# A change to a kernel

A Trainium2 kernel in Tile for eight cores. Each change is traced through the code before it is run; then its result is given, and at the end why.

## The inputs

From the reference program:

~~~python
D_MODEL = 2048
BATCH = 1
SEQ = 512
DEPTH = 2
GRID_W = 64
CTX_LEN = 256
EPS = 1e-6
CHUNK = 128
A_WIDTH = D_MODEL // 2
A_GROUPS = 8
A_GROUP_DIM = A_WIDTH // A_GROUPS
B_HEADS = 8
B_QK_DIM = 64
B_V_DIM = 2 * B_QK_DIM
B_QK_WIDTH = B_HEADS * 2 * B_QK_DIM
B_WIDTH = B_HEADS * B_V_DIM
Q_BLOCK = 128
ROPE_BASE = 10000.0
C_WIDTH = D_MODEL
C_CONV_W = 31
C_PAD = (C_CONV_W - 1) // 2
A_U_END = A_WIDTH
A_V_END = A_U_END + A_WIDTH
A_G_END = A_V_END + A_WIDTH
B_Q_END = A_G_END + B_QK_WIDTH
B_K_END = B_Q_END + B_QK_WIDTH
B_V_END = B_K_END + B_WIDTH
EVEN_IN = B_V_END + B_WIDTH
EVEN_MIX = A_WIDTH + B_WIDTH
ODD_IN = 3 * C_WIDTH
N_EVEN = (DEPTH + 1) // 2
N_ODD = DEPTH // 2
kernel_name = "hybrid_gmlp_diffattn_conformer_prefix_dit"
_first_inputs = setup_float32
~~~

The reference program's inputs, by name, type and shape, before any split over the cores:

~~~text
x: bfloat16 [1, 512, 2048]
c: bfloat16 [1, 2048]
ctx: bfloat16 [1, 256, 2048]
c_ctx: bfloat16 [2048]
e_norm_g: bfloat16 [1, 2048]
e_ada_w: bfloat16 [1, 2048, 6144]
e_ada_b: bfloat16 [1, 6144]
e_w_in: bfloat16 [1, 2048, 7168]
e_a_vnorm_g: bfloat16 [1, 1024]
e_a_ws: bfloat16 [1, 8, 128, 128]
e_a_bs: bfloat16 [1, 8, 128]
e_b_qnorm_g: bfloat16 [1, 64]
e_b_knorm_g: bfloat16 [1, 64]
e_b_lambda: bfloat16 [1, 4, 64]
e_b_onorm_g: bfloat16 [1, 128]
e_w_out: bfloat16 [1, 2048, 2048]
o_norm_g: bfloat16 [1, 2048]
o_ada_w: bfloat16 [1, 2048, 6144]
o_ada_b: bfloat16 [1, 6144]
o_w_in: bfloat16 [1, 2048, 6144]
o_dw_w: bfloat16 [1, 31, 2048]
o_dw_b: bfloat16 [1, 2048]
o_ln_g: bfloat16 [1, 2048]
o_ln_b: bfloat16 [1, 2048]
o_w_out: bfloat16 [1, 2048, 2048]
~~~

## The kernel

This version passes the check below. Parts that the changes do not touch are left out, as marked.

~~~python
import numpy as np
from concourse import bass, mybir
from concourse.bass_primitives import MemoryType
from concourse.libnrt import PhysicalAddress
from concourse.replica_groups import get_dma_mask_from_physical, logical_to_physical_core_id
AF = mybir.ActivationFunctionType
OP = mybir.AluOpType
AX = mybir.AxisListType
BF, F32, F16, I32 = mybir.dt.bfloat16, mybir.dt.float32, mybir.dt.float16, mybir.dt.int32
ALL = ("core_a", "core_b", "hbm")
ENG = {mybir.EngineType.PE, mybir.EngineType.Activation, mybir.EngineType.DVE, mybir.EngineType.Pool, mybir.EngineType.SP}
P = 128
# ... lines 13 to 37 left out
def kernel(tc, ins, outs):
    nc = tc.nc
    out = outs[0]
    V, S, T, G = nc.vector, nc.scalar, nc.tensor, nc.gpsimd
# ... lines 42 to 49 left out
    ):
        def psB(name):
            return ps.tile([P, 2, 512], F32, name=name, tag="B", bufs=2)
        def psS(name, dt=F32):
            n = 512 if dt == F32 else 1024
            return ps.tile([P, n], dt, name=name, tag="s", bufs=4)
# ... lines 56 to 86 left out
        ada_load(1)
        sync.dma_start(out=se[0:2, :], in_=row2(ins["e_norm_g"]))
        ada_b(se, ins["e_ada_b"], 2)
        sync.dma_start(out=xr[0], in_=xv[0])
        w0a_load(0)
        rb = cst.tile([P, 640], BF, name="rb")
        nc.gpsimd.memset(rb[:], 0.0)
        w0s = ins["e_w_in"][0].rearrange("(t p) (s c) -> s p t c", p=P, s=7)
        w0b = big.tile([P, 3, 16, P], BF, name="w0b", tag="w0b")
        sb = cst.tile([P, P], BF, name="sb")
        V.memset(sb[:], 0.0)
        rope = cst.tile([P, 4, 2, 64], F32, name="rope")
        wsr = cst.tile([P, P], BF, name="wsr")
        small = [
            (rb[0:1, 0:64], ins["e_b_qnorm_g"][:, :]),
            (rb[0:1, 64:128], ins["e_b_knorm_g"][:, :]),
            (rb[0:1, 128:384], ins["e_b_lambda"].rearrange("a b c -> a (b c)")),
            (sb[23:24, :], ins["e_b_onorm_g"][:, :]),
            (rb[0:1, 512:640], ins["e_a_bs"].rearrange("a b c -> a (b c)")),
            (rope[:].rearrange("p a b c -> p (a b c)"), rope_d[:, :]),
            (wsr[:], ins["e_a_ws"][0, 0]),
            (sb[8:10, :], row2(ins["o_norm_g"])),
            (sb[16:18, :], row2(ins["o_ln_g"])),
            (sb[18:20, :], row2(ins["o_ln_b"])),
            (sb[20:22, :], row2(ins["o_dw_b"])),
            (sb[22:23, :], ins["e_a_vnorm_g"][:, :]),
            (sb[32:94, :], ins["o_dw_w"][0].rearrange("k (j c) -> (k j) c", c=P)),
        ]
        xo = big.tile([P, 4, 256], BF, name="xo")
        wo0 = big.tile([P, 16, 256], BF, name="wo0")
        gt_ = cst.tile([P, 8], F32, name="gt_")
        def loads_main():
            for t in range(1, 16):
                if t < 4:
                    sync.dma_start(out=xr[t], in_=xv[t])
                w0a_load(t)
                if t == 4:
                    for i in range(2):
                        sync.dma_start(out=xr[4 + i], in_=cv_[i])
                if t == 5:
                    ada_load(0)
                if t >= 6 and small:
                    d, sr = small.pop(0)
                    sync.dma_start(out=d, in_=sr)
            for s in (1, 0, 2):
                sync.dma_start(out=w0b[:, s], in_=w0s[s][:, :, hd])
            for d, sr in small:
                sync.dma_start(out=d, in_=sr)
            ada_b(sb, ins["o_ada_b"], 10)
            sync.dma_start(out=ada[:, 2], in_=adav[2][:, :, own])
        def after(tile, c):
            sync.dma_start(out=gt_[:, c:c + 1], in_=tile[:, 0:1])
        a0m = [ex.tile([P, 4], F32, name=f"a0m{s}") for s in range(2)]
        a0g = [ex.tile([P, 8, 4], F32, name=f"a0g{s}") for s in range(2)]
        st0m = ex.tile([P, 4], F32, name="st0m")
        st0g = ex.tile([P, 8, 4], F32, name="st0g")
        yam = ex.tile([P, 512], BF, name="yam")
        yag = ex.tile([P, 8, 512], BF, name="yag")
        HS = (slice(0, 256), slice(256, 512))
        YS = (slice(0, 256), slice(256, 384), slice(384, 512))
        YQ = ((0, 1), (2,), (3,))
        ybm = [ex.tile([P, q.stop - q.start], BF, name=f"ybm{q.start}") for q in YS]
        ybt = ex.tile([P, 4096], BF, name="ybt")
        ybg = [ybt[:, 8 * q.start:8 * q.stop].rearrange("p (r f) -> p r f", r=8) for q in YS]
        st1m = ex.tile([P, 4], F32, name="st1m")
        st1g = ex.tile([P, 8, 4], F32, name="st1g")
        XN = (258, 256)
        x1m = [[ex.tile([P, XN[h]], BF, name=f"x1m{h}{j}") for j in range(2)] for h in range(2)]
        x1t_ = ex.tile([P, 16 * (XN[0] + XN[1])], BF, name="x1t_")
        x1o = (0, 16 * XN[0])
        x1g = [[x1t_[:, x1o[h] + 8 * XN[h] * j:x1o[h] + 8 * XN[h] * (j + 1)].rearrange("p (r f) -> p r f", r=8) for j in range(2)]
               for h in range(2)]
        st2m = ex.tile([P, 8], F32, name="st2m")
        st2g = ex.tile([P, 8, 8], F32, name="st2g")
        y2m_ = ex.tile([P, 1024], BF, name="y2m_")
        y2m = [y2m_[:, 256 * i:256 * i + 256] for i in range(4)]
        y2v = [yag[:].rearrange("p r f -> p (r f)").rearrange("p (i r f) -> p i r f", i=2, r=8),
               ybt[:].rearrange("p (i r f) -> p i r f", i=2, r=8)]
        y2g = [y2v[i // 2][:, i % 2] for i in range(4)]
        ogv = x1t_[:, 0:8192].rearrange("p (i r f) -> p i r f", i=4, r=8)
# ... lines 167 to 173 stand in the diff
                n = cc.remote_dma_broadcast_einops(dst, src[:], remote_sem=s, repeat="R p f -> S p R f")
                cc.wait_inc(s, n, acquire=[dst])
            def to_rank0(bufs):
                slots = [free_sems.pop() for _ in bufs]
                for arm in tc.SwitchCoreId([mybir.EngineType.Pool], n=512):
                    rank = arm.logical % 8
                    phys = [logical_to_physical_core_id(arm.logical - rank + r, arm.node_id_4) for r in range(8)]
                    masks = [get_dma_mask_from_physical(p, phys[0]) for p in phys]
                    if rank:
                        pa = PhysicalAddress.from_phys(phys[0], node_id=arm.node_id_4)
                        for b, s in zip(bufs, slots):
                            cc.remote_dma(b[:, rank], b[:, 0], remote_sem=s, pid=pa.pnc, routing_id=pa.rid, dma_engine_mask=masks[rank])
                    else:
                        n = sum(m.bit_count() for m in masks[1:])
                        for b, s in zip(bufs, slots):
                            cc.wait_inc(s, n, acquire=[b[:, 1:8]])
            def rsqrt(dst, src, shape, E=V):
                k = "v" if E is V else "g"
                h = wk.tile(shape, F32, name="rs_h", tag="rs_h" + k)
                ti = wk.tile(shape, I32, name="rs_i", tag="rs_i" + k)
                t = wk.tile(shape, F32, name="rs_t", tag="rs_t" + k)
                V.tensor_scalar(ti[:], src.bitcast(I32), 1, None, op0=OP.logical_shift_right)
                E.tensor_scalar(h[:], src, -0.5, None, op0=OP.mult)
                E.tensor_scalar(ti[:], ti[:], -1.0, 1597463007.0, op0=OP.mult, op1=OP.add)
                y = ti[:].bitcast(F32)
                for _ in range(2):
                    E.tensor_tensor(t[:], y, y, op=OP.mult)
                    E.tensor_tensor(t[:], t[:], h[:], op=OP.mult)
                    if E is V:
                        E.scalar_tensor_tensor(dst, t[:], 1.5, y, op0=OP.add, op1=OP.mult)
                    else:
                        E.tensor_scalar(t[:], t[:], 1.5, None, op0=OP.add)
                        E.tensor_tensor(dst, t[:], y, op=OP.mult)
                    y = dst
            idb = cst.tile([P, P], BF, name="idb")
            idh = cst.tile([P, P], F16, name="idh")
            V.tensor_copy(idb[:], idf[:])
            V.tensor_copy(idh[:], idf[:])
            onesb = cst.tile([P, P], BF, name="onesb")
            onesf = cst.tile([P, P], F32, name="onesf")
            G.memset(onesb[:], 1.0)
            G.memset(onesf[:], 1.0)
            ssx = cst.tile([P, 6], F32, name="ssx")
            rx = cst.tile([P, 6], F32, name="rx")
            xT = big.tile([P, 16, 768], BF, name="xT", tag="hi")
            def x_T(i):
                for h in range(2):
                    pt = psS("pt", BF)
                    for k in range(8):
                        t = 8 * h + k
                        T.transpose(pt[:, k * P:(k + 1) * P], xr[i][:, t * P:(t + 1) * P], idb[:])
                    (S.copy if h == 0 else V.tensor_copy)(xT[:, 8 * h:8 * h + 8, i * P:(i + 1) * P],
                                                          pt[:].rearrange("p (t c) -> p t c", c=P))
            def x_stats(i):
                S.activation(wo0[:, 0:8, :].rearrange("p a b -> p (a b)"), xr[i], AF.Square, accum_out=ssx[:, i:i + 1])
            sac = cst.tile([32, P], F32, name="sac")
            S.activation(sac[:], sa[:], AF.Silu)
            pc = psS("pc")
            T.transpose(pc[:, 0:32], sac[:], idf[0:32, 0:32])
            sgd = cst.tile([P, 1], F32, name="sgd")
            ch = cst.tile([P, 16, 4], F16, name="ch")
            pcv = pc[:, 0:32].rearrange("p (c t) -> p t c", c=2)
            V.tensor_copy(ch[:, :, 0:2], pcv)
            V.tensor_tensor(ch[:, :, 2:4], pcv, ch[:, :, 0:2], op=OP.subtract)
            def ada_mv(w, s, dst, first=True):
                for t in range(16):
                    for j in range(2):
                        T.matmul(dst[:, j * 4:j * 4 + 4], lhsT=w[:, s, t, j * P:(j + 1) * P], rhs=ch[:, t, :],
                                 start=(first and t == 0 and j == 0), stop=(t == 15), skip_group_check=True)
            pa = psS("pa")
            ada_mv(ada, 1, pa[:, 0:8])
            psm = psS("psm", BF)
            T.transpose(psm[:, 0:32], se[:], idb[0:32, 0:32])
            sm = cst.tile([P, P], F32, name="sm")
            V.tensor_copy(sm[:, 0:8], psm[:, 0:8])
            after(sm, 0)
            loads_main()
            mb = cst.tile([P, 4, 2], F32, name="mb")
            mg = cst.tile([P, 2, 2], F32, name="mg")
            V.tensor_scalar(mb[:, 0:2], sm[:, 4:6].unsqueeze(2).broadcast_to([P, 2, 2]), 1.0, None, op0=OP.add)
# ... lines 254 to 265 left out
            def bcast_rows_d(vec, name, E):
# ... lines 267 to 269 left out
                E.tensor_copy(vh[:], vec[:, 0:4])
                for i in range(4):
                    E.tensor_scalar(d[:, 0, i * P:(i + 1) * P], idb[:], vec[:, i:i + 1], None, op0=OP.mult)
                E.tensor_tensor(vl[:], vec[:, 0:4], vh[:], op=OP.subtract)
                for i in range(4):
                    E.tensor_scalar(d[:, 1, i * P:(i + 1) * P], idb[:], vl[:, i:i + 1], None, op0=OP.mult)
                return d
            def bcast_rows_pe(d, name):
                p = psS(name)
                for q in range(2):
                    T.matmul(p[:], lhsT=onesb[:], rhs=d[:, q, :], start=(q == 0), stop=(q == 1))
                return p
            def bcast_consts():
                pb = psS("pb")
                T.matmul(pb[:], lhsT=onesb[:], rhs=rb[:, 0:512], start=True, stop=True)
                pb2 = psS("pb2")
                T.matmul(pb2[:, 0:P], lhsT=onesb[:], rhs=rb[:, 512:640], start=True, stop=True)
# ... lines 287 to 339 left out
            def pass_x(t, rows):
                wh, wl = wp[t]
                for i in rows:
                    T.matmul(acc(i), lhsT=xT[:, t, i * P:(i + 1) * P], rhs=wh, start=(t == 0), stop=False)
                for i in rows:
# ... lines 345 to 352 left out
            def sh_w(t, secs):
                for q in secs:
                    w = w0a[:, t, q * P:(q + 1) * P] if q < 4 else w0b[:, q - 4, t, :]
                    T.matmul(pw7[:, q * 4:q * 4 + 4], lhsT=w, rhs=sh4[:, t, :], start=(t == 0 and q == 0), stop=(t == 15),
                             skip_group_check=True)
# ... lines 358 to 365 left out
            rwz = [cst.tile([P, 512], BF, name=f"rwz{z}") for z in range(2)]
            for z in (sh3p, shr, i3p, ir, *rwz):
# ... lines 368 to 378 left out
            def sh_rows(secs, c0):
                pr = psS("psr", F16)
                for n, (q, c) in enumerate(secs):
                    T.transpose(pr[:, n * P:(n + 1) * P], sh3p[:, 6 * q + 3 * c:6 * q + 3 * c + P], idh[:])
                S.copy(shr[0:3, c0:c0 + len(secs) * P], pr[0:3, 0:len(secs) * P])
            def x_rstd(t):
                V.tensor_scalar(t[:], ssx[:], 1.0 / 2048, EPS, op0=OP.mult, op1=OP.add)
                S.preload_act_table_set("natural_log_exp_and_others")
                S.activation(rx[:], t[:], AF.Ln)
                S.activation(rx[:], rx[:], AF.Exp, scale=-0.5)
            def x_inv(t):
                V.tensor_tensor(inv[:], t[:], rx[:], op=OP.mult)
                split3(lambda x: i3[:, :, x], inv[:], ((0, 1), 2))
            def x_rstd_pe():
                pr = psS("pir", F16)
                for i in range(6):
                    T.transpose(pr[:, i * P:(i + 1) * P], i3p[:, 3 * i:3 * i + P], idh[:])
                S.copy(ir[0:3, :], pr[0:3, 0:6 * P])
            def x_rexp():
                for lo, n, g, r0 in ((0, 4, 4, 0), (16, 2, 2, 4)):
                    v = rexp[:, lo:lo + n * g].rearrange("p (i g) -> p i g", g=g)
                    V.tensor_copy(v, rx[:, r0:r0 + n].unsqueeze(2).broadcast_to([P, n, g]))
                V.scalar_tensor_tensor(r2e[:], rexp[:], 1.0 / 64, rexp[:], op0=OP.mult, op1=OP.mult)
            def x_rstd_b():
                prx = bcast_rows_pe(dhr[0], "prx")
                S.copy(rxb[:], prx[:])
            rexp = cst.tile([P, 20], F32, name="rexp")
            r2e = cst.tile([P, 20], F32, name="r2e")
            rxb = wcr[:, 1536:2560].bitcast(F32)
            LAG = 4
            wp, wpc = {}, {}
            cx = psS("cx")
            pw7 = psS("pw7")
            wp[0] = wprime(0)
            x_T(0)
            sh4v = sh4[:].rearrange("p (r j) c -> p r j c", j=2)
            shg = a0g[1][:].rearrange("p r (j c) -> p r j c", c=2)
            for t in range(16 + LAG):
                if 4 <= t < 14:
                    wp[t + 2] = wprime(t + 2)
                u = t - LAG
                if 0 <= u < 14:
                    wpc[u + 2] = wprime_c(u + 2)
                if t == 0:
                    pass_x(0, (0,))
                    x_T(1)
                    wp[1] = wprime(1)
                    pass_x(0, (1,))
                    x_T(2)
                    pass_x(1, (0, 1))
                    wp[2] = wprime(2)
                    pass_x(0, (2,))
                    pass_x(1, (2,))
                    x_T(3)
                    wp[3] = wprime(3)
                    pass_x(2, (0, 1, 2))
                    for tt in range(3):
                        pass_x(tt, (3,))
                    wp[4] = wprime(4)
                    wpc[0] = wprime_c(0)
                    wp[5] = wprime(5)
                    wpc[1] = wprime_c(1)
                elif t < 3:
                    continue
                elif t < 16:
                    pass_x(t, (0, 1, 2, 3))
                if u >= 0:
                    pass_c(u)
                if t == 3:
                    x_T(4)
                    x_T(5)
                if t == 4:
                    pa2 = psS("pa2")
                    ada_mv(ada, 0, pa2[:, 0:8])
                    ada_out(1, pa2)
                if t == 6:
                    V.tensor_copy(sh4v[:, :, :, 0:2], shg)
                    V.tensor_tensor(sh4v[:, :, :, 2:4], shg, sh4v[:, :, :, 0:2], op=OP.subtract)
                if 4 <= t < 10:
                    x_stats(t - 4)
                if t == 10:
                    xs_t = wk.tile([P, 6], F32, name="xs_t", tag="xs_t")
                    x_rstd(xs_t)
# ... lines 462 to 468 stand in the diff
                if t == 9:
# ... lines 470 to 476 stand in the diff
                    T.transpose(pw[:, P:2 * P], sb[:], idb[:])
# ... lines 478 to 487 stand in the diff
                    pgv = pg[:, 0:8].rearrange("p (j c) -> p j c", c=4)
                    gtl = cst.tile([P, 2], F32, name="gtl")
                    V.tensor_tensor(gtl[:], pgv[:, :, 2], sm[:, 6:8], op=OP.add)
                    V.tensor_tensor(gt0[:], pgv[:, :, 0], gtl[:], op=OP.add)
                if t == 12:
                    sh_cols(0, 4)
                if t == 14:
                    sh_rows(((0, 0), (1, 0), (2, 0), (3, 0), (1, 1), (2, 1)), 0)
                if 11 <= t < 16:
                    for tt in range(3 * (t - 11), min(16, 3 * (t - 11) + (3 if t < 15 else 4))):
                        sh_w(tt, (5, 4, 6))
                        if tt % 2 == 0:
                            S.activation(w0bh[:, :, tt, :], w0b[:, :, tt, :], AF.Copy, scale=a_of(tt, 0))
                        else:
                            G.tensor_scalar(w0bh[:, :, tt, :], w0b[:, :, tt, :], a_of(tt, 0), None, op0=OP.mult)
                if t == 15:
                    for i in range(4):
                        T.matmul(acc(i), lhsT=ir[:, i * P:(i + 1) * P], rhs=shr[:, 0:512], start=False, stop=True)
            x_rexp()
            for i in range(2):
                T.matmul(cx[:, i * 256:(i + 1) * 256], lhsT=ir[:, (4 + i) * P:(5 + i) * P], rhs=shr[:, 512:768], start=False, stop=True,
                         skip_group_check=True)
            v16 = cst.tile([P, 6, P], F16, name="v16")
            gbg = wcr[:, 2560:3584].bitcast(F32).rearrange("p (i c) -> p i c", i=4)
            ssk = cst.tile([P, 20], F32, name="ssk")
            rk = cst.tile([P, 20], F32, name="rk")
            qn = {}
            def src_qk(i):
                if i < 4:
                    return acc(i)[:, 0:256].rearrange("p (g d) -> p g d", d=64), slice(i * 4, i * 4 + 4)
                j = i - 4
                return cx[:, j * 256:j * 256 + 128].rearrange("p (g d) -> p g d", d=64), slice(16 + 2 * j, 18 + 2 * j)
            def ev_sq(i):
                s, sl = src_qk(i)
                n = s.shape[1]
                sq = wk.tile([P, 4, 64], F32, name="sqk", tag="f1k", bufs=7)
                S.activation(sq[:, 0:n], s, AF.Square)
                V.tensor_reduce(ssk[:, sl], sq[:, 0:n], axis=AX.X, op=OP.add)
            def ev_rs(sl):
                V.tensor_tensor(ssk[:, sl], ssk[:, sl], r2e[:, sl], op=OP.mult)
                V.tensor_scalar(ssk[:, sl], ssk[:, sl], EPS, None, op0=OP.add)
                rsqrt(rk[:, sl], ssk[:, sl], [P, sl.stop - sl.start])
                V.tensor_tensor(rk[:, sl], rk[:, sl], rexp[:, sl], op=OP.mult)
            def ev_qn(i):
                s, sl = src_qk(i)
                n = s.shape[1]
                qn[i] = cst.tile([P, n, 64], F32, name=f"qn{i}")
                V.tensor_tensor(qn[i][:, 0:n], s, rk[:, sl].unsqueeze(2).broadcast_to([P, n, 64]), op=OP.mult)
            def ev_v(i):
                if i < 4:
                    S.activation(v16[:, i, :], acc(i)[:, 256:384], AF.Copy, scale=rx[:, i:i + 1])
                    S.activation(gbg[:, i, :], acc(i)[:, 384:512], AF.Silu, scale=rx[:, i:i + 1])
                else:
                    S.activation(v16[:, i, :], cx[:, (i - 4) * 256 + 128:(i - 4) * 256 + 256], AF.Copy, scale=rx[:, i:i + 1])
            tqs = {}
            def rope1(i):
                ev_qn(i)
                R = wk.tile([P, 4, 64], F32, name="R", tag="f1k", bufs=7)
                Bm = None
                if i < 4:
                    Bm = wk.tile([P, 4, 64], F32, name="Bm", tag="f1k", bufs=7)
                    for g in range(2):
                        qv = qn[i][:, 2 * g:2 * g + 2].rearrange("p m (h r f) -> p m h r f", h=2, r=2)
                        bv = Bm[:, 2 * g:2 * g + 2].rearrange("p m (h r f) -> p m h r f", h=2, r=2)
                        sv = sg[:, i, g].rearrange("p (h r f) -> p h r f", h=2, r=2)
                        G.tensor_tensor(R[:, 2 * g:2 * g + 2], qn[i][:, 2 * g:2 * g + 2],
                                        cg[:, i, g].unsqueeze(1).broadcast_to([P, 2, 64]), op=OP.mult)
                        for r in range(2):
                            V.tensor_tensor(bv[:, :, :, r, :], qv[:, :, :, 1 - r, :],
                                            sv[:, :, r, :].unsqueeze(1).broadcast_to([P, 2, 2, 16]), op=OP.mult)
                else:
                    V.tensor_tensor(R[:, 2:4], qn[i][:, 0:2], bc[:, 64:128].unsqueeze(1).broadcast_to([P, 2, 64]), op=OP.mult)
                tqs[i] = (R, Bm)
            def rope2(i):
                R, Bm = tqs[i]
                tq = wk.tile([P, 640], F16, name="tq", tag="tq", bufs=2)
                tqs[i] = tq
                tv = tq[:, P:640].rearrange("p (g d) -> p g d", d=128)
                kb = 2 if i < 4 else 0
                if i < 4:
# ... lines 568 to 574 left out
            def rope_pe(i, copy=S.copy):
                tq = tqs[i]
                pq = psS("pq", F16)
# ... lines 578 to 601 left out
            def fill(dst, q, t0, t1):
                for t in range(t0, t1):
                    T.matmul(dst[:], lhsT=w0bh[:, q - 4, t, :], rhs=xT[:, t, 0:512], start=(t == 0), stop=False)
                if t1 == 16:
                    c0 = 768 + (q - 4) * P
                    T.matmul(dst[:], lhsT=shr[:, c0:c0 + P], rhs=ir[:, 0:512], start=False, stop=True)
            sh_cols(4, 7)
            pv = psS("pv")
# ... lines 610 to 636 left out
            pu = psS("pu")
# ... lines 638 to 648 left out
            pgl = psS("pgl")
# ... lines 650 to 675 left out
            pxo = psS("pxo", BF)
# ... lines 677 to 702 left out
            def diag_w(qt, E=None):
# ... lines 704 to 707 left out
                if E is S:
# ... lines 709 to 718 left out
            def mix_pe(qt):
                pps[qt] = []
                for c in range(2):
                    pp = psS("pp")
# ... lines 723 to 727 left out
            def mix_ev(qt, c, E):
                if c == 0:
                    PTs[qt] = wk.tile([P, 768], F16, name="PT", tag="PT")
                E(PTs[qt][:, c * 384:(c + 1) * 384], pps[qt][c][:, 0:384])
            def pv_pe(qt):
                pos[qt] = pos[0][:, P:2 * P] if qt == 1 else psS("po")[:, 0:(2 * P if qt == 0 else P)]
# ... lines 734 to 747 left out
            def finish_b(h):
                py = psS("py", F16)
# ... lines 750 to 762 left out
            def gmlp_mix_pe():
                pmx = psS("pmx")
# ... lines 765 to 803 left out
            def taps(j, E, qs=(0, 1)):
                n = 31 - ND[j]
                shape = [P, n, 64]
                for q in qs:
                    w = (sm[:, 32:94], smx[:, 0:62])[q]
                    w = w.rearrange("p (k j) -> p k j", j=2)[:, ND[j]:31, j]
                    E.tensor_tensor(dgw[:, j, ND[j]:31, q * 64:q * 64 + 64], w.unsqueeze(2).broadcast_to(shape),
# ... lines 811 to 813 left out
            def warm(n):
                w = psS("warm")
# ... lines 816 to 823 left out
            po_ = psS("po_")
# ... lines 825 to 874 left out
            def w0a(j, r0, r1):
                w0(j, slice(0, 512), yag, 0, True, r0, r1)
            def w0b(h, j):
                w0(j, YS[h], ybg[h], 8, False)
            w0a(0, 0, 5)
            finish_a(0, 2)
            pv_pe(2)
            pv_sq(2)
            diag_w(3)
            w0a(0, 5, 6)
            mix_pe(3)
            finish_a(2, 3)
            finish_y(0)
            mix_ev(3, 0, S.copy)
            finish_y(1)
            mix_ev(3, 1, S.copy)
            finish_b(0)
            w0a(0, 6, 8)
            finish_b(1)
            pv_pe(3)
            pv_sq(3)
            finish_a(3, 4)
            w0a(1, 0, 5)
            finish_y(2)
            finish_b(2)
            def x1_send(h, j):
                hs = HS[h]
                V.scalar_tensor_tensor(x1m[h][j][:, 0:256], px1[j][:, 0, hs], ga[:, j:j + 1], xa[:, j, hs], op0=OP.mult, op1=OP.add)
                gather(x1g[h][j], x1m[h][j])
            x1b = late[:, 1024:2048].rearrange("p (j c) -> p j c", j=2)
            sqx = late[:, 2048:3072].rearrange("p (j c) -> p j c", j=2)
            shw = cst.tile([P, 4], F32, name="shw")
            w0a(1, 5, 8)
            w0b(0, 0)
            x1_send(0, 0)
            w0b(0, 1)
            x1_send(0, 1)
            for j in range(2):
                w0b(1, j)
                w0b(2, j)
                x1_send(1, j)
                V.scalar_tensor_tensor(x1b[:, j, :], px1[j][:, 0, :], gt0[:, j:j + 1], xoT[:, j, :], op0=OP.mult, op1=OP.add)
                S.activation(sqx[:, j, :], x1b[:, j, :], AF.Square)
            def proj(dst, s, j, h0=0, h1=2, t0=0, t1=16):
                for h in range(h0, h1):
                    for t in range(t0, t1):
                        r, jj = t % 8, t // 8
                        n = 257 if h == 0 else 256
                        T.matmul(dst[h][:, 0:n], lhsT=w1[:, s, 2 * r + jj, j * P:(j + 1) * P],
                                 rhs=x1g[h][jj][:, r, 0:n], start=(t == 0), stop=(t == 15), skip_group_check=True)
            def halves(name):
                p = psB(name)
                return [p[:, 0], p[:, 1], p[:, :, 0:256], p[:, 0, 256:257]]
            pst = psS("pst")
            pb = [halves("pb0"), None]
            pa = [halves("pa0"), None]
            proj(pb[0], 1, 0, 0, 1, 0, 8)
            proj(pa[0], 0, 0, 0, 1, 0, 8)
            for i in range(4):
                for j in range(2):
                    T.matmul(pst[:, i:i + 1], lhsT=sqx[:, j, i * P:(i + 1) * P], rhs=onesb[:, 0:1], start=(j == 0), stop=(j == 1))
            V.tensor_copy(st1m[:], pst[:, 0:4])
            gather(st1g[:], st1m)
            after(st1m, 2)
            sync.dma_start(out=wo1[:], in_=ins["o_w_out"][0].rearrange("(t p) d -> p t d", p=P))
            yp = [late[:, 9216:9760], late[:, 9760:10304]]
            for j in range(2):
                G.memset(yp[j][:, 0:15], 0.0)
                G.memset(yp[j][:, 527:542], 0.0)
            def two(a):
                return a.rearrange("p (h c) -> p h c", h=2)
            def glu_b(j, pb):
                tb = wk.tile([P, 512], F32, name="tb", tag="f2k", bufs=4)
                V.tensor_tensor(two(tb[:]), pb[2], two(rbc[:]), op=OP.mult)
                V.tensor_copy(shw[:, 2 + j:3 + j], pb[3])
                S.activation(tb[:], tb[:], AF.Sigmoid, bias=shw[:, 2 + j:3 + j])
                return tb
            def glu_a(j, pa):
                ta = wk.tile([P, 512], F32, name="ta", tag="f2k", bufs=4)
                V.tensor_tensor(two(ta[:]), pa[2], two(rbc[:]), op=OP.mult)
# ... lines 955 to 965 stand in the diff
                T.matmul(p[:, 0:n * P], lhsT=onesb[:], rhs=rw[:, 0:n * P], start=True, stop=True)
                return p
            def pairs(name):
                p = cst.tile([P, 8 + 126], BF, name=name)
                G.memset(p[:], 0.0)
                return p, p[:, 0:8].rearrange("p (q x) -> p q x", x=2)
            def hilo(dst, src, E=V):
                E.tensor_copy(dst[:, :, 0], src)
                E.tensor_tensor(dst[:, :, 1], src, dst[:, :, 0], op=OP.subtract)
            cvb = late[:, 5120:6144].rearrange("p (j c) -> p j c", j=2)
            sqc = late[:, 6144:7168].rearrange("p (j c) -> p j c", j=2)
            accs = [late[:, 0:1024].bitcast(F32), late[:, 2048:3072].bitcast(F32)]
            yx = [late[:, 10304 + 288 * j:10304 + 288 * j + 286] for j in range(2)]
            def cross(j, E0, E1):
                for i, E in enumerate((E0, E1)):
                    E(yx[j][64 * i:64 * i + 64, :], yp[j][64 - 64 * i:128 - 64 * i, 256 * i:256 * i + 286])
            def tap_w(j, k):
                return sm[:, 32 + 2 * k + j:33 + 2 * k + j]
            def conv_dve(j, k0, k1):
                for k in range(k0, k1):
                    if k == 0:
                        V.tensor_scalar(accs[j], yp[j][:, k:k + 512], tap_w(j, k), sm[:, 20 + j:21 + j], op0=OP.mult, op1=OP.add)
                    else:
                        V.scalar_tensor_tensor(accs[j], yp[j][:, k:k + 512], tap_w(j, k), accs[j], op0=OP.mult, op1=OP.add)
            def conv(j, pc):
                for k in range(ND[j], 31):
                    for i in range(2):
                        r = slice(64 * i, 64 * i + 64)
                        for g in range(2):
                            y = yp[j][r, 256 * i + k:256 * i + k + 256] if g == i else yx[j][r, k:k + 256]
                            q = 0 if g == i else 64
                            T.matmul(pc[64 * g:64 * g + 64, i, 0:256], lhsT=dgw[r, j, k, q:q + 64], rhs=y,
                                     start=(k == ND[j]), stop=(k == 30), tile_position=(64 * i, 64 * g))
            def conv_ev(j, pc):
                for h in range(2):
                    hs = slice(h * 256, (h + 1) * 256)
                    V.tensor_tensor(cvb[:, j, hs], pc[:, h, 0:256], accs[j][:, hs], op=OP.add)
                    S.activation(sqc[:, j, hs], cvb[:, j, hs], AF.Square)
            def ln_stats():
                pst2 = psS("pst2")
                for q, src in enumerate((cvb, sqc)):
                    for i in range(4):
                        for j in range(2):
                            T.matmul(pst2[:, q * 4 + i:q * 4 + i + 1], lhsT=src[:, j, i * P:(i + 1) * P], rhs=onesk[:, 0:1],
                                     start=(j == 0), stop=(j == 1))
                V.tensor_copy(st2m[:], pst2[:, 0:8])
                gather(st2g[:], st2m)
            sgt = late[:, 7168:8192].rearrange("p (j c) -> p j c", j=2)
            def gate(c):
                if c == 0:
                    for j in range(2):
                        tg = wk.tile([P, 256], F32, name="tg", tag="f2k", bufs=4)
                        V.tensor_tensor(tg[:], pgh[0][:, j, 0:256], rbc[:, 0:256], op=OP.mult)
                        V.tensor_copy(shw[:, j:j + 1], pgh[0][:, j, 256:257])
                        S.activation(sgt[:, j, 0:256], tg[:], AF.Silu, bias=shw[:, j:j + 1])
                    return
                cs = slice(c * P, (c + 1) * P)
                tg = wk.tile([P, 2, P], F32, name="tg", tag="f2k", bufs=4)
                V.tensor_tensor(tg[:], pgt[c - 2], rbc[:, cs].unsqueeze(1).broadcast_to([P, 2, P]), op=OP.mult)
# ... lines 1025 to 1035 stand in the diff
                V.tensor_tensor(z[:], cvb[:, :, c], (pm[:, c] if i else pm).unsqueeze(1).broadcast_to([P, 2, P]), op=OP.subtract)
                return z
            def ln_z(i, pr, z):
                c = slice(i * P, (i + 1) * P)
                V.tensor_tensor(z[:], z[:], (pr[:, c] if i else pr).unsqueeze(1).broadcast_to([P, 2, P]), op=OP.mult)
                for j in range(2):
                    S.activation(z[:, j], z[:, j], AF.Silu, scale=sm[:, 16 + j:17 + j], bias=sm[:, 18 + j:19 + j])
                return z
            def ln_y(i, z):
                V.tensor_tensor(y2m[i].rearrange("p (j c) -> p j c", j=2), z[:], sgt[:, :, i * P:(i + 1) * P], op=OP.mult)
                gather(y2g[i], y2m[i])
            def final(i):
                pf = psS("pf")
                for t in range(16):
                    c0 = (t % 2) * P
                    T.matmul(pf[:, 0:256], lhsT=y2g[i][:, t // 2, c0:c0 + P], rhs=wo1[:, t, :], start=(t == 0), stop=False, skip_group_check=True)
                for j in range(2):
                    T.matmul(pf[:, j * P:(j + 1) * P], lhsT=x1b[:, j, i * P:(i + 1) * P], rhs=idb[:], start=False, stop=(j == 1),
                             skip_group_check=True)
                V.tensor_copy(og[i][:, 0], pf[:, 0:256])
            proj(pb[0], 1, 0, 0, 1, 8, 16)
            proj(pa[0], 0, 0, 0, 1, 8, 16)
            proj(pb[0], 1, 0, 1, 2, 0, 8)
            s1 = cst.tile([P, 4], F32, name="s1")
            V.tensor_reduce(s1[:], st1g[:].rearrange("p r i -> p i r"), axis=AX.X, op=OP.add)
            V.tensor_scalar(s1[:], s1[:], 1.0 / 2048, EPS, op0=OP.mult, op1=OP.add)
            r1 = cst.tile([P, 4], F32, name="r1")
            S.activation(r1[:], s1[:], AF.Ln)
            S.activation(r1[:], r1[:], AF.Exp, scale=-0.5)
            v1p, v1 = pairs("v1")
            hilo(v1, r1[:])
            rbc = late[:, 4096:5120].bitcast(F32)
            onesk = cst.tile([P, 1], BF, name="onesk")
            V.memset(onesk[:], 1.0 / 2048)
# ... lines 1070 to 1076 stand in the diff
            proj(pa[0], 0, 0, 1, 2)
            tb0 = glu_b(0, pb[0])
            glu(0, pa[0], glu_a(0, pa[0]), tb0)
            pb[1] = halves("pb1")
            pa[1] = halves("pa1")
            proj(pb[1], 1, 1)
            cross(0, G.tensor_copy, G.tensor_copy)
            conv_dve(0, 0, 3)
            for q in range(4):
                G.tensor_tensor(wo1[:, 4 * q:4 * q + 4], wo1[:, 4 * q:4 * q + 4], gtb[:].unsqueeze(1).broadcast_to([P, 4, 256]), op=OP.mult)
            tb1 = glu_b(1, pb[1])
            proj(pa[1], 0, 1)
            conv_dve(0, 3, ND[0])
            glu(1, pa[1], glu_a(1, pa[1]), tb1)
            cross(1, V.tensor_copy, S.copy)
            pc = [psB("pc0"), psB("pc1")]
            conv(0, pc[0])
            conv_dve(1, 0, 2)
            conv_ev(0, pc[0])
            conv(1, pc[1])
            conv_dve(1, 2, ND[1])
            conv_ev(1, pc[1])
            pgh = [psB("pgh0")]
            pgt = []
            def gate_ps():
                pgt.append(psS("pgt")[:, 0:256].rearrange("p (j c) -> p j c", j=2))
            todo = [(c, j, t) for c in (0, 2, 3) for j in range(2) for t in range(16)]
            def gates(n):
                for c, j, t in todo[:n]:
                    if c == 0:
                        proj([pgh[0][:, j, :]], 2, j, 0, 1, t, t + 1)
                    else:
                        cs = slice(c * P - 256, c * P - 128)
                        T.matmul(pgt[c - 2][:, j, :], lhsT=w1[:, 2, 2 * (t % 8) + t // 8, j * P:(j + 1) * P],
                                 rhs=x1g[1][t // 8][:, t % 8, cs], start=(t == 0), stop=(t == 15), skip_group_check=True)
                del todo[:n]
            gates(8)
            ln_stats()
            S.preload_act_table_set("natural_log_exp_and_others")
            s2 = cst.tile([P, 8], F32, name="s2")
            var = cst.tile([P, 4], F32, name="var")
            r2 = cst.tile([P, 4], F32, name="r2")
            vmp, vm = pairs("vm")
            vrp, vr = v1p, v1
            V.tensor_reduce(s2[:], st2g[:].rearrange("p r i -> p i r"), axis=AX.X, op=OP.add)
            V.tensor_tensor(var[:], s2[:, 0:4], s2[:, 0:4], op=OP.mult)
            V.tensor_copy(vm[:, :, 0], s2[:, 0:4])
            V.tensor_tensor(var[:], s2[:, 4:8], var[:], op=OP.subtract)
            V.tensor_tensor(vm[:, :, 1], s2[:, 0:4], vm[:, :, 0], op=OP.subtract)
            V.tensor_scalar(var[:], var[:], 0.0, EPS, op0=OP.max, op1=OP.add)
# ... lines 1127 to 1153 stand in the diff
            z.append(ln_z(3, pr, ln_c(3, pm)))
            ln_y(2, z[2])
            gate(3)
# ... lines 1157 to 1163 stand in the diff
~~~

## The check

Each version is built for the chip and then run in the instruction-level simulator with its race detector on. The run must end, and the outputs must be finite and agree with the reference within bounds. A version can fail by a data race, a semaphore race, a deadlock, NaN or inf, wrong values, a read of memory that it has not written, or a refusal by the build. The simulator fills memory that was never written with NaN and refuses most reads of bytes that still belong to an earlier tile. Tile gives a tile its slot at its first write; tiles of one tag take their slots in the order in which the code first writes them, while other ready work may be reordered; a deadlock over slots is found when the kernel is built.

## Change 1, to the kernel above

~~~diff
--- before.py
+++ after.py
@@ -167,7 +167,7 @@
         og = [ogv[:, i] for i in range(4)]
         og[2] = wo0[:].rearrange("p t d -> p (t d)")[:, 0:2048].rearrange("p (r f) -> p r f", r=8)
         dests = [wo0, *a0g, st0g, yag, ybt, st1g, x1t_, st2g]
-        with tc.manual_schedule(engines=ENG), tc.collective(replica_groups=[list(range(8))], shared_outs=[d[:] for d in dests], sems=25) as cc:
+        with tc.manual_schedule(engines=ENG), tc.collective(replica_groups=[list(range(8))], shared_outs=[d[:] for d in dests], sems=26) as cc:
             free_sems = list(cc.sems)
             def gather(dst, src):
                 s = free_sems.pop()
@@ -462,7 +462,7 @@
                 if t == 11:
                     x_inv(xs_t)
                     dhr = [bcast_rows_d(rx, "prx", G)]
-                if t == 13:
+                if t == 14:
                     x_rstd_b()
                 if t == 12:
                     x_rstd_pe()
@@ -470,7 +470,7 @@
                     lamt = bcast_consts()
                 if t == 10:
                     lam_exp(lamt)
-                if t == 14:
+                if t == 13:
                     lam_consts()
                     pw = psS("pw", BF)
                     T.transpose(pw[:, 0:P], wsr[:], idb[:])
@@ -478,10 +478,7 @@
                     wsT = cst.tile([P, P], BF, name="wsT")
                     S.copy(wsT[:], pw[:, 0:P])
                     S.copy(sm[:, 8:P], pw[:, P + 8:2 * P])
-                if 6 <= t < 11:
-                    for tt in range(3 * (t - 6), 3 * (t - 6) + (3 if t < 10 else 4)):
-                        sh_w(tt, range(4))
-                if t == 14:
+                if t == 15:
                     pg = psS("pg")
                     ada_mv(ada, 2, pg[:, 0:8])
                     gt0 = cst.tile([P, 2], F32, name="gt0")
@@ -955,11 +952,13 @@
                 return ta
             def glu(j, pa, ta, tb):
                 V.scalar_tensor_tensor(yp[j][:, 15:527], ta[:], pa[3], tb[:], op0=OP.add, op1=OP.mult)
-            def rows_t(vecs, n, name, z, E):
+            def rows_t(vecs, n, name):
                 pt = psS(name + "t", BF)
                 for q in range(n):
                     T.transpose(pt[:, q * P:(q + 1) * P], vecs[:, 2 * q:2 * q + P], idb[:])
-                E(rwz[z][0:2, 0:n * P], pt[0:2, 0:n * P])
+                return pt
+            def rows_ev(pt, n, z):
+                V.tensor_copy(rwz[z][0:2, 0:n * P], pt[0:2, 0:n * P])
                 return rwz[z]
             def rows_b(rw, n, name):
                 p = psS(name)
@@ -1025,11 +1024,13 @@
                 for j in range(2):
                     S.activation(sgt[:, j, cs], tg[:, j], AF.Silu, bias=shw[:, j:j + 1])
             d2 = late[:, 8704:9216].rearrange("p (k x c) -> p k x c", k=2, x=2)
-            def diag_b(k, v, p):
+            def diag_b(k, v):
                 for x in range(2):
                     V.tensor_scalar(d2[:, k, x], idb[:], v[:, 0, x:x + 1], None, op0=OP.mult)
+                p = psS("p0")
                 for x in range(2):
-                    T.matmul(p[:, k * P:(k + 1) * P], lhsT=onesb[:], rhs=d2[:, k, x], start=(x == 0), stop=(x == 1))
+                    T.matmul(p[:, 0:P], lhsT=onesb[:], rhs=d2[:, k, x], start=(x == 0), stop=(x == 1))
+                return p[:, 0:P]
             def ln_c(i, pm):
                 c = slice(i * P, (i + 1) * P)
                 z = wk.tile([P, 2, P], F32, name="z", tag="f2k", bufs=4)
@@ -1070,7 +1071,7 @@
             taps(0, G, (1,))
             taps(1, G)
             S.activation(sgd[:], s1[:, 0:1], AF.Sigmoid)
-            rw1 = rows_t(v1p, 4, "prb", 0, V.tensor_copy)
+            rw1 = rows_ev(rows_t(v1p, 4, "prb"), 4, 0)
             proj(pb[0], 1, 0, 1, 2, 8, 16)
             prb = rows_b(rw1, 4, "prb")
             S.copy(rbc[:], prb[:])
@@ -1127,27 +1128,27 @@
             S.activation(r2[:], var[:], AF.Ln)
             S.activation(r2[:], r2[:], AF.Exp, scale=-0.5)
             S.activation(sgd[:], s1[:, 0:1], AF.Silu)
-            p0 = psS("p0")
-            gates(14)
-            diag_b(0, vm, p0)
-            rwm = rows_t(vmp, 4, "pm", 0, V.tensor_copy)
+            gates(17)
+            p0m = diag_b(0, vm)
+            pmt = rows_t(vmp, 4, "pm")
+            c0 = ln_c(0, p0m)
             hilo(vr, r2[:])
+            gates(7)
+            p0r = diag_b(1, vr)
+            z = [ln_z(0, p0r, c0)]
+            gate(0)
+            rwm = rows_ev(pmt, 4, 0)
+            prt = rows_t(vrp, 4, "pr")
+            rwr = rows_ev(prt, 4, 1)
+            gate_ps()
+            gates(24)
+            pm = rows_b(rwm, 4, "pm")
+            pr = rows_b(rwr, 4, "pr")
             gates(8)
-            diag_b(1, vr, p0)
-            gates(2)
-            c0 = ln_c(0, p0[:, 0:P])
-            z = [ln_z(0, p0[:, P:2 * P], c0)]
-            rwr = rows_t(vrp, 4, "pr", 1, V.tensor_copy)
-            gate(0)
-            pm = rows_b(rwm, 4, "pm")
-            gate_ps()
-            gates(14)
-            pr = rows_b(rwr, 4, "pr")
-            gates(18)
             gate_ps()
             gates(32)
+            ln_y(0, z[0])
             z.append(ln_z(1, pr, ln_c(1, pm)))
-            ln_y(0, z[0])
             z.append(ln_z(2, pr, ln_c(2, pm)))
             ln_y(1, z[1])
             gate(2)
@@ -1157,7 +1158,7 @@
             ln_y(3, z[3])
             for i in range(4):
                 final(i)
-            rows = [(0, 0, P), (1, 0, P), (2, 0, P), (3, 0, 64), (3, 64, P)]
+            rows = [(0, 0, 64), (0, 64, P), (1, 0, P), (2, 0, P), (3, 0, 64), (3, 64, P)]
             to_rank0([og[i][a:b] for i, a, b in rows])
             for i, a, b in rows:
                 sync.dma_start(out=out[0, i * P + a:i * P + b, :], in_=og[i][a:b].rearrange("p r f -> p (r f)"))
~~~

### Trace

1. Hunks in order.
 - `sems=25` becomes `sems=26`: the semaphore list of the collective.
 - `x_rstd_b()` moves from t=13 to t=14: PSUM tag "s" tile `prx`, then `rxb`.
 - `lam_consts()`, `pw`, `wsT` and the `sm[:, 8:P]` copy move from t=14 to t=13.
 - The block `if 6 <= t < 11: ... sh_w(tt, range(4))` is deleted: it wrote `pw7` columns 0:16. The `pg`/`gt0` block moves from t=14 to t=15.
 - `rows_t` is split into `rows_t` (transposes to a tag "s" tile) and `rows_ev` (copy to `rwz[z]`).
 - `diag_b` takes its own `p0` tile on each call and writes columns 0:128.
 - `rw1` uses the split pair.
 - The layer-norm tail is reordered: new gate counts, and two `p0` tiles.
 - `rows` gets six entries instead of five: the first `og[0]` send is split at partition 64.

2. Semaphores. `to_rank0` does `slots = [free_sems.pop() for _ in bufs]`, so six buffers take six semaphores where five were taken. No `gather` call is added or removed in the diff, so the need rises by one and the list rises by one. Each buffer keeps its own semaphore. The Trainium skill's page on DMA says two transfers in flight on one semaphore can satisfy each other's wait; separate slots avoid that. `cc.wait_inc(s, n, acquire=[b[:, 1:8]])` with `n` summed from the seven masks is unchanged per buffer. Closed.

3. Row ranges. (0,0,64) and (0,64,128) cover `og[0]` disjointly. The output slices are rows 0:64 and 64:128. Sender and receiver use the same list. Closed.

4. The deleted block. What wrote each column of `pw7` before? `sh_w` writes `pw7[:, q * 4:q * 4 + 4]` with `start=(t == 0 and q == 0)`. Old trips: t=6 gave tt 0..2, t=8 gave 6..8, t=10 gave 12..15, each with q=0..3. So columns 0:16 were accumulated over all sixteen tt, and the call tt=0, q=0 was the only one with `start=True`.

5. What still writes `pw7`? The printed call is `sh_w(tt, (5, 4, 6))` for 11 <= t < 16: t=11 gives tt 0..2, t=13 gives 6..8, t=15 gives 12..15. These touch columns 20:24, 16:20 and 24:28. No trip has q=0, so columns 0:16 get no write and no matmul on this tile has `start=True`.

6. Could a left-out line supply q=0..3? If one did, the passing version would have computed those sections twice, since the deleted trips already run every tt from 0 to 15 once. A hidden complete second pass is therefore unlikely. The diff adds no replacement call; its other loop edits move only `x_rstd_b`, `lam_consts` and `pg`.

7. Who reads columns 0:16? At t=12 `sh_cols(0, 4)` runs. Its body is left out, but its arguments name sections 0 to 3, and `sh_rows(((0, 0), (1, 0), (2, 0), (3, 0), ...), 0)` at t=14 then transposes `sh3p[:, 6 * q + 3 * c:...]` for q=0..3. The only matmul result for those sections is `pw7` columns 0:16. The rows go to `shr`, and `T.matmul(acc(i), lhsT=ir[...], rhs=shr[:, 0:512], start=False, stop=True)` adds them to every accumulator. The values are live, not dead.

8. What bytes does that read meet? `pw7 = psS("pw7")` is a tag "s" tile with four slots. Its first write is now at t=11, with tt=0, q=5. By then the tag has been through `pc`, `pa`, `psm`, the `pt` tiles of `x_T`, `pa2` and others, so the slot has been owned by an earlier tile. Columns 0:16 hold that tile's bytes, never written under `pw7`. The check refuses most reads of bytes that still belong to an earlier tile. The first evacuation at t=12 is such a read.

9. A second effect at t=11. With no `start=True`, the Trainium skill's PSUM page says a matmul without `first_mm` adds where the written bit is set and overwrites where it is clear, and that such a group takes whatever an earlier matmul left. So columns 16:28 may also add stale data, depending on the slot's previous owner, which the printed lines do not fix. If the bits are set, that accumulation is itself an access to an older tile's data; if clear, columns 16:28 come out right. This is only possible, whereas step 8 holds on any schedule.

10. Does the later first write of `pw7` create a slot cycle? Its slot is taken later than before, so fewer tiles are held in t=6..10. `cx` keeps one slot, `pw7` one from t=11, and the short-lived `pir`, `pw`, `prx`, `psr`, `pg` are each written and copied out in turn. No printed line makes one wait for a later tile. Closed.

11. The moved t blocks. At t=14 `x_rstd_b` reads `dhr[0]`, made at t=11. At t=13 `lam_consts` follows `lam_exp` at t=10. At t=15 `pg` reads `ada[:, 2]`, loaded in `loads_main`; `gtl` reads `sm[:, 6:8]`, copied at the start. `gt0` is read at `x1b`, long after. Closed on printed lines; the bodies of `lam_consts` and `wprime_c` are left out.

12. Gate counts. Old: 8+14+8+2+14+18+32 = 96. New: 8+17+7+24+8+32 = 96, equal to 3*2*16 in `todo`. `gate(0)` comes after 8+17+7 = 32, all of c=0. The first `gate_ps()` precedes the next 32 (c=2), and the second precedes the last 32 (c=3). Every `pgt[c - 2]` exists when used. Closed.

13. Tag "s" in the tail: `pst2`, `p0m`, `pmt`, `p0r`, `prt`, `pgt`, `pm`, `pr`, `pgt`. The fifth reuses `pst2`, copied to `st2m`. The sixth reuses `p0m`, last read by `ln_c(0, p0m)`, earlier in code. `pm` reuses `p0r` after `ln_z(0, p0r, c0)`, `pr` reuses `pmt` after `rows_ev(pmt, 4, 0)`, and the second `pgt` reuses `prt` after `rows_ev(prt, 4, 1)`. Every release precedes its waiter. Closed.

14. Operands in the tail. `rows_ev` is a VectorE copy from PSUM to SBUF, legal for that engine. `d2[:, 0]` and `d2[:, 1]` are separate. `ln_c(0, p0m)` receives `[P, 128]` and takes the `else pm` branch with i=0. `hilo(vr, r2[:])` writes `v1p` after `rw1` was taken from it, and `diag_b(1, vr)` follows. Closed.

15. Weighing. The tail rewrite holds on the printed lines. The deleted `sh_w(tt, range(4))` leaves `pw7` columns 0:16 unwritten while `sh_cols(0, 4)` consumes them at t=12, on every schedule. The missing `start=True` is a second, less certain fault that would show as wrong values if the first were not caught. The forecast is a refused read of bytes that this tile never wrote.

Verdict before the run: it reads memory that it has not written, or goes out of bounds (chance of passing: 3 in 100).

### Result

The version read memory that it had not written, or went out of bounds.

~~~text
concourse.bass_interp.WorkerFailure: Worker process crashed during simulation: 1 (exit code 1), 2 (exit code 1), 3 (exit code 1), 4 (exit code 1), 5 (exit code 1), 6 (exit code 1), 7 (exit code 1), 8 (exit code 1)
Worker 1 raised RuntimeError: Attempt to read data for psum tensor pw7_304 (id: 7) accessed memory that's potentially conflicting with
- pt_443 (line 55, id: 17)
- pa2_489 (line 55, id: 20)
~~~

## Trying a fix

Steps 4 to 8 found this: the refused tensor `pw7_304` is the tile whose columns 0:16 lost their writer. The older owners of those bytes are `pt_443` and `pa2_489`. The repair must supply sections 0 to 3 before t=12, with the tile's only `start=True`.

~~~diff
--- before.py
+++ after.py
@@ -479,4 +479,7 @@
                     S.copy(wsT[:], pw[:, 0:P])
                     S.copy(sm[:, 8:P], pw[:, P + 8:2 * P])
+                if 6 <= t < 11:
+                    for tt in range(3 * (t - 6), 3 * (t - 6) + (3 if t < 10 else 4)):
+                        sh_w(tt, range(4))
                 if t == 15:
                     pg = psS("pg")
~~~

The sixteen calls again write columns 0:16 between t=6, after `sh4` is filled, and t=10, before `sh_cols(0, 4)`. The call with tt=0 and q=0 clears the written bits for columns 16:28 too. The slot is again held from t=6, beside `cx`, leaving two for the moved `pw`, `prx`, `psr` and `pg`, each short-lived. The tail and the six sends were hidden behind the first fault; their counts and releases close on the printed lines, so passing is likely. Chance of passing: 91 in 100.

The patched version passed the check.

The run confirms that the restored lines remove the refused read and that the rest of the change passes with them; the patched version was not run on a chip. The patch cures the fault. It gives up only the deletion of the `sh_w(tt, range(4))` block, and adds no wait beyond those its writes need. That the sections are needed before t=12 rests on the left-out body of `sh_cols`. Of the four tiles that the try calls moved, `psr` was not: `sh_rows` stays at t=14.

## Why change 1 failed

The rule is the check's own: most reads of bytes that still belong to an earlier tile are refused, and this read is one of them. A tile takes over its slot at its first write, but each write vouches only for the columns it covers, and by t=12 the remaining calls cover 16:28 alone. Before the change the deleted calls wrote columns 0:16 ahead of `sh_cols(0, 4)`.

A chip would very likely be harmed: `sh_rows` carries sections 0 to 3 into `shr`, and `rhs=shr[:, 0:512]` is added to every `acc(i)`, so stale PSUM would enter the result (not run).

The trace in hindsight. The forecast before the run was right. Steps 4, 5, 7 and 8 decided it, and both tiles that the message lists are in step 8's list. Step 13 holds on a recount: the fifth tile, `prt`, follows `pst2`, the sixth, the first `pgt`, follows `p0m`, and `pm`, `pr` and the second `pgt` follow `p0r`, `pmt` and `prt`. Steps 7 and 8 rested on the left-out body of `sh_cols`. Step 15 went too far in calling the missing start a fault that would show as wrong values. If the listed tiles are the last writers of the slot, `pa2` came last: its `start=True` cleared the written bits of the whole bank and its matmuls set them again only in columns 0:8, so columns 16:28 would be overwritten rightly, the harmless branch of step 9. The patched version restores the starting matmul in any case. The patched version leaves the moved blocks and the tail standing, so those doubts close in the simulator.

To carry over. When a change deletes a loop of accumulating matmuls into a shared PSUM tile, list which columns and which start flag came only from it, and check every remaining reader of those columns.
